# A change to a kernel

A Trainium2 kernel in raw Bass. Each change is traced through the code before it is run; then its result is given, and at the end why.

## The inputs

From the reference program:

~~~python
D_MODEL = 1024
BATCH = 1
SEQ = 128
DEPTH = 1
DEC_BATCH = 1
DEC_SEQ = 512
PAST_LEN = 128
GRID_W = 64
MIX_W = D_MODEL
LRU_W = MIX_W // 2
LRU_BLOCKS = 8
LRU_BS = LRU_W // LRU_BLOCKS
LRU_CONV = 4
LRU_PAD_L = 2
LRU_PAD_R = 1
RGLRU_C = 8.0
GLA_W = MIX_W - LRU_W
GLA_HEADS = 4
GLA_DV = GLA_W // GLA_HEADS
GLA_DK = GLA_DV // 2
GLA_QK = GLA_HEADS * GLA_DK
GLA_RANK = 16
GLA_TAU = 16.0
GLA_CHUNK = 64
N_GROUPS = 4
EXP_PER_GROUP = 4
N_EXPERTS = N_GROUPS * EXP_PER_GROUP
TOP_K_IN_GROUP = 2
D_EXPERT = 256
EPS = 1e-6
IN_SIZES = (LRU_W, LRU_W, GLA_QK, GLA_QK, GLA_W, GLA_W, 2 * GLA_RANK)
IN_SPLITS = tuple(int(s) for s in np.cumsum(IN_SIZES)[:-1])
IN_COLS = int(sum(IN_SIZES))
kernel_name = "hybrid_lru_gla_hmoe_diffusion_step"
~~~

The reference program's inputs, by name, type and shape:

~~~text
x_prompt: float32 [1, 128, 1024]
x_sample: float32 [1, 512, 1024]
state_lru: float32 [1, 1, 2, 512]
state_gla: float32 [1, 1, 2, 4, 64, 128]
c: float32 [1, 1024]
c_ctx: float32 [1024]
ada_w: float32 [1, 1024, 6144]
ada_b: float32 [1, 6144]
norm1_g: float32 [1, 1024]
w_in: float32 [1, 1024, 2592]
conv_w: float32 [1, 4, 512]
conv_b: float32 [1, 512]
lru_wr: float32 [1, 2, 8, 64, 64]
lru_br: float32 [1, 2, 512]
lru_wi: float32 [1, 2, 8, 64, 64]
lru_bi: float32 [1, 2, 512]
lru_lam: float32 [1, 2, 512]
gla_wg: float32 [1, 2, 16, 256]
gla_bg: float32 [1, 2, 256]
gla_norm_g: float32 [1, 128]
w_out: float32 [1, 1024, 1024]
norm2_g: float32 [1, 1024]
router_gw: float32 [1, 1024, 4]
router_gb: float32 [1, 4]
router_ew: float32 [1, 1024, 16]
router_eb: float32 [1, 16]
exp_w13: float32 [1, 16, 1024, 512]
exp_w2: float32 [1, 16, 256, 1024]
final_g: float32 [1024]
~~~

## The kernel

This version passes the check below. Parts that the changes do not touch are left out, as marked.

~~~python
from contextlib import ExitStack
import concourse.bass as bass
from concourse import mybir
F32 = mybir.dt.float32
I32 = mybir.dt.int32
U32 = mybir.dt.uint32
ALU = mybir.AluOpType
ACT = mybir.ActivationFunctionType
AX = mybir.AxisListType
P = 128
EPS = 1e-6
GRID_W = 64
# ... lines 13 to 15 left out
def hybrid_step(nc, x_prompt, x_sample, state_lru, state_gla, c, c_ctx, ada_w, ada_b, norm1_g, w_in,
# ... lines 17 to 19 left out
    D = x_sample.shape[2]
    NS = x_sample.shape[1]
    NP = x_prompt.shape[1]
    N = NS + NP
    KD = D // P
    NT = N // P
# ... lines 26 to 35 left out
    NG = router_gw.shape[2]
    NE = router_ew.shape[2]
# ... lines 38 to 42 left out
    NU = NE + NOV
# ... lines 44 to 52 left out
    xacc_d = nc.dram_tensor("residual_rows", [N, D], F32).ap()
    ctx = ExitStack()
    with ctx:
        def sb(name, shape, dt=F32):
            return ctx.enter_context(nc.sbuf_tensor(name, shape, dt))
        def sem(name):
            return ctx.enter_context(nc.semaphore(name))
        W_WORDS = KD * 512
        wring = sb("wring", [P, 3, W_WORDS])
        xres = sb("xres", [P, NT, D])
# ... lines 63 to 93 left out
        S = tmp[:, o0:o0 + 4 * NST * DV].rearrange("p (g c v) -> p g c v", g=4, c=NST)
# ... lines 95 to 122 left out
        xr = xres[:, 0:3, :]
        ob = xres[:, 3:5, :]
        g2 = tmp[:, 10 * N:10 * N + D]
# ... lines 126 to 128 left out
        block_cols = [0, 1, 2, 4, 5, 6, 7, 9, 10, 11, 14, 15, 12]
# ... lines 130 to 132 left out
        NB = len(block_cols)
        W1 = 3
        def block_loads(u):
            own, wave = block_cols[u], block_cols[u] // NG
# ... lines 137 to 158 left out
        before = sb("before", [P, P])
        mask = sb("mask", [P, 2, P])
        wgb = sb("wgb", [4 * 2 * RANK, 2 * QK])
        wgd = sb("wgd", [P, KD, 2 * RANK])
        hb = sb("hb", [P, 16])
        lam = sb("lam", [P, 6, 8])
        lfin = sb("lfin", [P, 8])
        lfin_t = sb("lfin_t", [8, P])
        dec = sb("dec", [P, 4, NC])
        st = sb("st", [P, 4, NT])
        rw = sb("rw", [P, KD, NG + NE])
        rbias = sb("rbias", [P, NG + NE])
        spaces = {"mid": [4 * N + 2 * D, 10 * N], "end": [14 * N + 5 * D, TMPW], "low": [2 * D + 64, 4 * N]}
        def scratch_of(a, b, space="end"):
            lo, hi = spaces[space]
            assert lo + a * b <= hi
            spaces[space][0] += a * b
            return tmp[:, lo:lo + a * b].rearrange("p (a b) -> p a b", a=a)
        sel_a = scratch_of(2 * NT, P, "mid").rearrange("p (i t) n -> p i t n", i=2)
        rwA = scratch_of(2 * KD, NG + NE, "mid").rearrange("p (s k) n -> p s k n", s=2)
        cb = scratch_of(2, NG + NE, "mid")
        shifted = scratch_of(2, NG + NE, "mid")
        lg = scratch_of(NT, NE + 2 * NG)
        top8 = scratch_of(2 * NT, 8).rearrange("p (a t) e -> p a t e", a=2)
        at8 = scratch_of(2, 8).bitcast(U32)
        le8 = scratch_of(1, 8)[:, 0, :]
        r4 = scratch_of(5, NT * NG).rearrange("p a (t e) -> p a t e", t=NT)
        r16 = scratch_of(3, NT * NE).rearrange("p a (t e) -> p a t e", t=NT)
        csum = scratch_of(NT, NE)
        tok_sel = scratch_of(2, NT * NE)
        th_scr = csum.rearrange("p a b -> p (a b)")[:, 0:NE * NT].rearrange("p (a b) -> p a b", a=NE)
        tok_sel = tok_sel.rearrange("p a (t e) -> p a t e", t=NT)
        gate_sel = scratch_of(2, NT * 2 * NE)
        eid_c = gate_sel.rearrange("p a b -> p (a b)")[:, 0:NOV * NE].rearrange("p (a b) -> p a b", a=NOV)
        gate_sel = gate_sel.rearrange("p a (t h e) -> p a t h e", t=NT, h=2)
        oh_scr = scratch_of(2, NT * NE).rearrange("p a (t e) -> p a t e", t=NT)
        rt2 = scratch_of(6, 2 * NT)
        tok_sum = scratch_of(1, NE)[:, 0, :]
        ov_sel_a = tmp[:, 14 * N:14 * N + 2 * NT * P].rearrange("p (n q) -> p n q", n=2 * NT)
        ov_sel_b = tmp[:, 14 * N + 2 * NT * P:14 * N + 2 * NT * (P + 2 * NOV)].rearrange("p (n q) -> p n q", n=2 * NT)
        rt3 = scratch_of(4, 2 * NT)
        rt = sb("rt", [P, 8, NT])
        xb = rt[:, :, :].rearrange("p a t -> p (a t)")[:, 0:2 * LC].rearrange("p (c s) -> p c s", c=LC)
        numbers = sb("numbers", [P, P])
        tokid = sb("tokid", [P, NT])
        thresholds = sb("thresholds", [P, NT])
        cnt = sb("cnt", [P, 6, NE])
        eidf = sb("eidf", [P, NOV + 1])
        eidi = sb("eidi", [P, NOV + 1], I32)
        slot_tok = sb("slot_tok", [P, NU], I32)
        ordi = sb("ordi", [P, NE], I32)
        FIN, FAR = 1024, 4096
        coded = scratch_of(2, NU, "low")
        prompt = scratch_of(1, NU, "low")[:, 0, :]
# ... lines 213 to 218 stand in the diff
        in_wave = scratch_of(NW, NE, "low")
        wave_of = scratch_of(1, NE, "low")[:, 0, :]
        cap_of = scratch_of(1, NE, "low")[:, 0, :]
        ordf = scratch_of(1, NE, "low")[:, 0, :]
        tok_table = scratch_of(1, NE, "low")[:, 0, :]
        tok_rows = scratch_of(1, NE, "low")[:, 0, :]
        wave_scr = scratch_of(NW, NE, "low")
        gate_scr = scratch_of(2, NW * NE).rearrange("p h (w e) -> p h w e", w=NW)
        un = scratch_of(5, NE, "mid")
        ov_idx = sb("ov_idx", [P, 4], I32)
        ov_num = sb("ov_num", [P, 2])
        ps = ctx.enter_context(nc.psum_tensor("ps", [P, 3, 1024], F32))
        ms = ctx.enter_context(nc.psum_tensor("ms", [P, 2, 512], F32))
        aside = {"ad2": 0, "aT2": 1, "ad3": 0, "aT3": 1, "ad0": 0, "ad1": 1, "aT0": 0, "aT1": 1, "adx": 0, "aTx": 1}
        turned_keys = [f"kT{g}" for g in range(4)]
        turned_heads = {f"oT{t}": t % 2 for t in range(NT)}
        order = [("xT4", "D"), ("xT5", "A"), ("xT6", "D"), ("xT7", "D"), ("ad2", "A"), ("xT0", "A"), ("aT2", "D"), ("xT1", "A"),
                 ("xT2", "A"), ("xT3", "D")]
        order += [("ad3", "A"), ("aT3", "D"), ("ad0", "A"), ("ad1", "A"), ("aT0", "D"), ("aT1", "D"), ("xl0", "A"), ("adx", "A"),
                  ("aTx", "D"), ("xl1", "A"), ("xl2", "A")]
        n_head = len(order)
        modulations = [2, 3, 0, 1, "x"] + list(range(4, 12))
        def gates_order(ch):
            return [(f"lr{ch}{s}{w}", "A") for s in range(2) for w in range(2)]
        def adaln(*js):
            return [(f"ad{j}", "A") for j in js]
        def turned(*js):
            return [(f"aT{j}", "D") for j in js]
        order += gates_order(0) + [("xl3", "A")] + gates_order(1)
        order += adaln(4, 5) + [("gd", "A"), ("k0", "A")]
        order += [(f"g{g}", "A") for g in range(4)] + turned(4, 5) + [("k1", "A")] + gates_order(2) + gates_order(3)
        order += [("q0", "A"), ("q1", "A")] + adaln(6, 7)
        order += [("v0", "A")] + turned(6, 7) + [("v1", "A")] + adaln(8, 9)
        order += [("v2", "A")] + turned(8, 9) + [("v3", "A")] + adaln(10, 11) + [("v4", "A")] + turned(10, 11)
        for g in range(4):
            order += [(f"kT{g}", "A"), (f"at{g}0", "D"), (f"at{g}1", "D"), (f"og{g}", "A"), (f"kvA{g}", "D"), (f"kvB{g}", "D")]
        for t in range(4):
            order += [(f"yl{t}", "A"), (f"o{t}", "D")] + [(f"oT{t - 1}", "D")] * (t > 0)
        order += [("o4", "D"), ("oT3", "D")]
        for t in range(NT):
            order += [(f"hh{t - 1}", "A")] * (t > 0) + [(f"mx{t}", "D")] + [(f"oT{NT - 1}", "D")] * (t == 0)
        order += [(f"hh{NT - 1}", "A")]
        ring = [name for name, _ in order if name not in aside and name not in turned_keys and name not in turned_heads]
        ring.remove("og0")
        ring.insert(ring.index("kvB0") + 1, "og0")
        ring = ring[:ring.index("o4")] + ["mx0", "o4"]
        for t in range(NT - 1):
            ring += [f"mx{t + 1}", f"hh{t}"]
        ring += [f"hh{NT - 1}"]
        place = {name: n for n, name in enumerate(ring)}
        made = {name: n + 1 for n, (name, _) in enumerate(order)}
        for g in range(4):
            at_og = made[f"og{g}"]
# ... lines 272 to 279 left out
        def product(name):
# ... lines 281 to 284 left out
            return ms[:, aside[name], :] if name in aside else ps[:, place[name] % RING, :]
# ... lines 286 to 363 left out
        x1_out = sem("x1_out")
        decoded = sem("decoded")
        xr_in = [sem(f"xr_in{i}") for i in range(3)]
        back_out = [sem(f"back_out{i}") for i in range(3)]
        z_half = sem("z_half")
# ... lines 369 to 405 left out
        y_taken = sem("y_taken")
        moe_done = sem("moe_done")
        ov = {n: sem("ov_" + n) for n in ("tok", "w", "gx", "xT", "xg", "hid", "silu", "act", "aT", "at", "y", "g2", "yg", "z", "sq", "root", "rec", "fin", "out", "made", "sel",
# ... lines 409 to 444 left out
        def _(sp):
# ... lines 446 to 452 left out
            def load_tile(name, i):
                dst = wring[:, slot_of[name], :].rearrange("p (k n) -> p k n", k=KD)
                sp.wait_ge(product_ready, made[tiled[name][0][i]])
                cols = slice(i * P, (i + 1) * P)
                sp.dma_start(dst[:, :, cols], source[name][:, :, cols]).then_inc(tile_in[i], 16)
# ... lines 458 to 532 left out
            for t in range(NT):
# ... lines 534 to 549 left out
                sp.dma_start(xacc_d[t * P:(t + 1) * P, :], xres[:, t, :]).then_inc(x1_out, 16)
# ... lines 551 to 572 left out
            with sp.If(n_over > 0):
                with sp.Fori(0, NOV) as i:
                    with sp.If(n_over > i):
# ... lines 576 to 579 left out
                        sp.sem_inc(ov_turns, 1)
# ... lines 581 to 583 left out
        def _(pool):
            n_chain = [0]
            def link(ins):
                n_chain[0] += 1
                ins.then_inc(pool_chain, 1)
                pool.wait_ge(pool_chain, n_chain[0])
            nc.gpsimd.memset(eps[:, :], EPS).then_inc(eps_set, 1)
            nc.gpsimd.memset(cs[:, :, :], 0.0).then_inc(cs_zero, 1)
            nc.gpsimd.memset(gd[:, 0:KD * 32], 0.0).then_inc(cs_zero, 1)
            link(nc.gpsimd.memset(ident[:, :], 0.0))
            nc.gpsimd.affine_select(out=ident[:, :], in_=ident[:, :], compare_op=ALU.not_equal, fill=1.0, base=0,
                                    pattern=[[-1, P]], channel_multiplier=1).then_inc(consts, 1)
            nc.gpsimd.memset(zero[:, :], 0.0)
            nc.gpsimd.memset(wgb[:, :], 0.0)
            link(nc.gpsimd.memset(ones[:, :], 1.0))
            nc.gpsimd.memset(lruw[:, :, :, :, :].rearrange("p w s c n -> p (w s c n)"), 0.0).then_inc(consts, 1)
            nc.gpsimd.memset(xlp[:, :, 0:PADS].rearrange("p c (r w) -> p c r w", w=PAD)[:, :, :, 0:2], 0.0)
            nc.gpsimd.memset(xlp[:, :, 0:PADS].rearrange("p c (r w) -> p c r w", w=PAD)[:, :, :, PAD - 1:PAD], 0.0)
            nc.gpsimd.memset(xlp[:, :, PADS:PADS + 2], 0.0)
            nc.gpsimd.memset(xlp[:, :, XLP - 1:XLP], 0.0).then_inc(xlp_zero, 1)
            nc.gpsimd.affine_select(out=before[:, :], in_=ones[:, :], compare_op=ALU.is_gt, fill=0.0, base=0,
                                    pattern=[[1, P]], channel_multiplier=-1)
            nc.gpsimd.affine_select(out=mask[:, 0, :], in_=ones[:, :], compare_op=ALU.is_ge, fill=0.0, base=0,
                                    pattern=[[1, P]], channel_multiplier=-1)
            link(nc.gpsimd.affine_select(out=mask[:, 1, :], in_=ones[:, :], compare_op=ALU.is_ge, fill=0.0, base=0,
                                         pattern=[[-1, P]], channel_multiplier=1))
            link(nc.gpsimd.memset(mask[0:CHUNK, 0, CHUNK:P], 0.0))
            link(nc.gpsimd.memset(mask[CHUNK:P, 1, 0:CHUNK], 0.0))
            nc.gpsimd.iota(numbers[:, :], pattern=[[1, P]], base=0, channel_multiplier=0, allow_small_or_imprecise_dtypes=True)
            nc.gpsimd.iota(thresholds[:, :], pattern=[[P, NT]], base=0, channel_multiplier=0, allow_small_or_imprecise_dtypes=True)
            nc.gpsimd.memset(slot_tok[:, :], 0)
            nc.gpsimd.iota(tokid[:, :], pattern=[[P, NT]], base=-N, channel_multiplier=1, allow_small_or_imprecise_dtypes=True) \
                .then_inc(consts, 1)
            wait_taken(pool, "g3")
            link(nc.gpsimd.memset(gd[:, :], 1.0))
            nc.gpsimd.memset(gd[:, :].rearrange("p (c i) -> p c i", i=CHUNK)[:, :, 0:1], 0.0).then_inc(scan_mask, 1)
            pool.wait_ge(lru_done, 2)
            nc.gpsimd.memset(attb[:, :], 0.0)
            nc.gpsimd.memset(tmp[:, 8 * N:12 * N], 0.0).then_inc(att_zero, 1)
            wait_taken(pool, "q1")
            for g in range(4):
                r = 3 * (g % 2)
                last = CHUNK - 1 if g % 2 == 0 else 0
                pool.wait_ge(exps, g + 1)
                nc.gpsimd.tensor_tensor(gt[:, r + 2, :], gt[:, r + 2, :], kk[:, g // 2, :], ALU.mult).then_inc(kd_ready, 1)
                link(nc.gpsimd.tensor_copy(dec[:, g, :], qin[:, g, :].rearrange("p (c i) -> p c i", i=CHUNK)[:, :, last]))
                nc.gpsimd.tensor_tensor(qin[:, g, :], qin[:, g, :], q[:, g // 2, :], ALU.mult).then_inc(qin_ready, 1)
            def rows_at(col):
                return bass.IndirectOffsetOnAxis(ap=col.bitcast(U32), axis=0)
            def gather(u):
                b = u % 3
                e = block_cols[u]
                if u >= 3:
                    pool.wait_ge(x_turned, u - 2)
                pool.indirect_dma_start(gx[:, b, :], None, h2_d[:, :], rows_at(slot_tok[:, e:e + 1]),
                                        bounds_check=N - 1, oob_is_err=False).then_inc(gx_in[b], 16)
            def gather_residual(u):
                e = block_cols[u]
                if u >= 3:
                    pool.wait_ge(back_out[u % 3], 16 * (u // 3))
                if u in (10, 11):
# ... lines 645 to 657 stand in the diff
                pool.indirect_dma_start(y_sample[0], rows_at(out_row[:, 0, e:e + 1]), ob[:, u % 2, :], None,
                                        bounds_check=NS - 1, oob_is_err=False).then_inc(rows_done[u % 2], 16)
                pool.indirect_dma_start(y_prompt[0], rows_at(out_row[:, 1, e:e + 1]), ob[:, u % 2, :], None,
                                        bounds_check=NP - 1, oob_is_err=False).then_inc(rows_done[u % 2], 16)
            def all_landed():
                for i in range(3):
                    pool.wait_ge(back_out[i], 16 * ((NB - i + 2) // 3))
                for i in range(2):
                    pool.wait_ge(rows_done[i], 32 * (NB - W1) // 2)
            pool.wait_ge(routed, 1)
            for i in range(2):
                pool.wait_ge(h2_out[i], 16 * ((NT - i + 1) // 2))
# ... lines 670 to 678 stand in the diff
                if u + 4 < NB:
                    gather(u + 4)
                if u > W1:
# ... lines 682 to 690 stand in the diff
            pool.wait_ge(moe_done, 1)
            n_over = pool.value_load(eidi[0:1, NOV:NOV + 1], min_val=0, max_val=NOV)
            with pool.If(n_over > 0):
                all_landed()
                with pool.Fori(0, NOV) as i:
                    with pool.If(n_over > i):
                        pool.wait_ge(ov["tok"], i + 1)
                        pool.sem_inc(ov_turns, 1)
                        pool.indirect_dma_start(gx[:, 0, :], None, h2_d[:, :], rows_at(ov_idx[:, 0:1]),
                                                bounds_check=N - 1, oob_is_err=False).then_inc(ov["gx"], 16)
                        pool.indirect_dma_start(xr[:, 0, :], None, xacc_d[:, :], rows_at(ov_idx[:, 0:1]),
                                                bounds_check=N - 1, oob_is_err=False).then_inc(ov["gx"], 16)
                        pool.wait_ge(ov["fin"], i + 1)
                        pool.sem_inc(ov_turns, 1)
                        pool.indirect_dma_start(xacc_d[:, :], rows_at(ov_idx[:, 1:2]), xr[:, 0, :], None,
                                                bounds_check=N - 1, oob_is_err=False).then_inc(ov["out"], 16)
                        pool.indirect_dma_start(y_sample[0], rows_at(ov_idx[:, 2:3]), ob[:, 0, :], None,
                                                bounds_check=NS - 1, oob_is_err=False).then_inc(ov["out"], 16)
                        pool.indirect_dma_start(y_prompt[0], rows_at(ov_idx[:, 3:4]), ob[:, 0, :], None,
                                                bounds_check=NP - 1, oob_is_err=False).then_inc(ov["out"], 16)
                        pool.wait_ge(ov["out"], (i + 1) * 48)
                        pool.sem_inc(ov_turns, 1)
                    pool.nop()
            all_landed()
        @block.scalar
        def _(act):
            A = nc.scalar.activation
            n_chain = [0]
            def chain(ins):
                n_chain[0] += 1
                ins.then_inc(act_chain, 1)
            def settle():
                act.wait_ge(act_chain, n_chain[0])
            def ready(name):
                act.wait_ge(product_ready, made[name])
                return product(name)
            for n in range(len(sm_parts) // 2, len(sm_parts)):
                act.dma_start(*small_part(n)).then_inc(small_in, 16)
            act.dma_start(adab_in, ada_b.rearrange("a (m n) -> (a m) n", n=P)).then_inc(small_in, 16)
            def root(t):
                A(st[:, 2, t:t + 1], st[:, 0, t:t + 1], ACT.Sqrt, bias=eps[:, 0:1], scale=1 / D).then_inc(x_roots, 1)
            act.wait_ge(eps_set, 1)
            A(st[:, 3, 0:1], eps[:, 0:1], ACT.Sqrt)
            for t in (0, 2, 3, 4):
                act.wait_ge(x_in[t], 16)
                A(junk[:, t, :], xres[:, t, :], ACT.Square, accum_out=st[:, 0, t:t + 1]).then_inc(sums, 1)
                act.wait_ge(sums, t if t else 1)
                root(t)
                if t == 0:
                    act.wait_ge(first_square, 1)
                    root(1)
            A(st[:, 3, 1:2], eps[:, 0:1], ACT.Silu)
            act.wait_ge(cs_zero, 1)
# ... lines 744 to 930 left out
            def square(t, half):
                act.wait_ge(x1_half, 2 * t + half + 1)
                cols = slice(512 * half, 512 * half + 512)
                chain(A(gd[:, 0:512], xres[:, t, cols], ACT.Square, accum_out=st[:, 1 + 2 * half, t:t + 1]))
# ... lines 935 to 959 left out
            A(xgT[:, 0, KD // 2:, :].rearrange("p k n -> p (k n)"), ps[:, 0, 512:D], ACT.Copy).then_inc(x_taken, 1)
            silu_of(0)
            def row_roots(u):
                for h in range(2):
                    act.wait_ge(z_half, 2 * u + h + 1)
                    cols = slice(512 * h, 512 * h + 512)
                    A(sq[:, cols], xr[:, u % 3, cols], ACT.Square, accum_out=un[:, h, u:u + 1]).then_inc(z_sum, 1)
                    if h == 0:
                        act.wait_ge(z_sum, 3 * (u - W1) + 1)
                        A(un[:, 2, u:u + 1], un[:, 0, u:u + 1], ACT.Identity, bias=eps[:, 0:1], scale=1 / D).then_inc(z_sum, 1)
                act.wait_ge(z_sum, 3 * (u - W1) + 3)
                A(un[:, 3, u:u + 1], un[:, 1, u:u + 1], ACT.Sqrt, bias=un[:, 2, u:u + 1], scale=1 / D).then_inc(z_root, 1)
            for u in range(NB):
                if u + 1 < NB:
                    silu_of(u + 1)
                if u >= W1:
                    row_roots(u)
            n_over = act.value_load(eidi[0:1, NOV:NOV + 1], min_val=0, max_val=NOV)
            act.sem_inc(moe_done, 1)
            with act.If(n_over > 0):
                with act.Fori(0, NOV) as i:
                    with act.If(n_over > i):
# ... lines 982 to 984 left out
                        A(sq[:, :], xr[:, 0, :], ACT.Square, accum_out=un[:, 0, 0:1]).then_inc(ov["sq"], 1)
# ... lines 986 to 988 left out
                        act.sem_inc(ov_turns, 1)
                    act.nop()
        @block.tensor
        def _(pe):
# ... lines 993 to 1147 left out
            for g in range(4):
# ... lines 1149 to 1157 left out
                for t in range(NT):
                    cols = slice(t * P, (t + 1) * P)
                    for hh in range(2):
                        rows_h = slice(hh * DK, (hh + 1) * DK)
                        i = mm(dsts[hh][:, cols], gt[rows_h, r + 1, cols], gt[rows_h, r, cols], start=True, stop=True)
# ... lines 1163 to 1197 left out
            def attend(t):
                dst = start(f"o{t}")
                cols = slice(t * P, (t + 1) * P)
                for tt in range(HEADS // 2):
                    outs_of = [slice(hh * 512 + tt * DV, hh * 512 + (tt + 1) * DV) for hh in range(2)]
                    for hh in range(2):
                        mm(dst[:, outs_of[hh]], att[:, 2 * tt + hh, cols], v[:, t, (2 * tt + hh) * DV:(2 * tt + hh + 1) * DV],
# ... lines 1205 to 1310 left out
            mm(ps[:, 1, 512:512 + NE], ones[:, :], csum[:, NT - 1, :], start=True, stop=True, skip_group_check=True).then_inc(counted, 1)
            table(NT - 1)
            def gates_by_place():
                pe.wait_ge(gates_placed, 1)
                for n in range(2 * NT):
                    i = mm(ps[:, 1, 544:544 + 2 * NE], sel_a[:, n // NT, n % NT, :],
# ... lines 1317 to 1319 left out
            def turn_x(u):
# ... lines 1321 to 1324 left out
                for k in range(KD):
                    i = nc.tensor.transpose(ps[:, 0, k * P:(k + 1) * P], step_of(gx[:, u % 3, :], k), ident[:, :])
# ... lines 1327 to 1329 left out
            def hidden(u, ks):
# ... lines 1331 to 1343 left out
                for k in ks:
                    if u == 0 and k == KD // 2:
                        pe.wait_ge(x_taken, 1)
                    if shared is None:
                        i = mm(ms[:, b, :], xgT[:, b, k, :], e13[load_slot[own]][:, k, :], start=(k == 0), stop=(k == KD - 1))
                        continue
# ... lines 1350 to 1355 left out
            def turn_a(u):
# ... lines 1357 to 1360 left out
                for k in range(DC):
                    i = nc.tensor.transpose(ps[:, 1, k * P:(k + 1) * P], act_sb[:, b, :].rearrange("p (n k) -> p k n", k=DC)[:, k, :], ident[:, :])
                i.then_inc(a_turned, 1)
            def output(u):
# ... lines 1365 to 1370 left out
                for half in range(2):
                    if u:
                        pe.wait_ge(y_taken, 2 * u - 1 + half)
                    cols = slice(half * 512, (half + 1) * 512)
                    for k in range(DC):
                        if shared is None:
                            i = mm(ps[:, 2, cols], aT[:, b, k, :], e2[load_slot[own]][:, k, cols], start=(k == 0), stop=(k == DC - 1))
                            continue
                        for r in range(0, P, 32):
                            w = e2[load_slot[own if r < CAP else shared]]
                            i = mm(ps[r:r + 32, 2, cols], aT[:, b, k, r:r + 32], w[:, k, cols], start=(k == 0), stop=(k == DC - 1),
# ... lines 1382 to 1387 left out
            for u in range(NB):
                if u + 1 < NB:
                    hidden(u + 1, range(0, KD // 2))
                turn_a(u)
                if u + 2 < NB:
                    turn_x(u + 2)
                if u + 1 < NB:
# ... lines 1395 to 1398 left out
            with pe.If(n_over > 0):
# ... lines 1400 to 1403 left out
                with pe.Fori(0, NOV) as i:
                    with pe.If(n_over > i):
                        pe.wait_ge(ov["gx"], (i + 1) * 32)
                        for k in range(KD):
                            m = nc.tensor.transpose(ps[:, 0, k * P:(k + 1) * P], step_of(gx[:, 0, :], k), ident[:, :])
# ... lines 1409 to 1415 left out
                        for k in range(DC):
                            m = nc.tensor.transpose(ps[:, 1, k * P:(k + 1) * P], act_sb[:, 0, :].rearrange("p (n k) -> p k n", k=DC)[:, k, :], ident[:, :])
                        m.then_inc(ov["aT"], 1)
                        pe.wait_ge(ov["at"], i + 1)
                        for half in range(2):
                            for k in range(DC):
                                m = mm(ps[:, 2, half * 512:(half + 1) * 512], aT[:, 0, k, :], e2[0][:, k, half * 512:(half + 1) * 512],
# ... lines 1423 to 1425 left out
                        pe.sem_inc(ov_turns, 1)
                    pe.nop()
        @block.vector
        def _(dve):
            V = nc.vector
            tt_, ts_, stt = V.tensor_tensor, V.tensor_scalar, V.scalar_tensor_tensor
# ... lines 1432 to 1437 left out
            def link(ins):
                chain(ins)
                settle()
# ... lines 1441 to 1446 left out
            for t in range(NT):
                dve.wait_ge(x_roots, t + 1)
                link(V.reciprocal(st[:, 1, t:t + 1], st[:, 2, t:t + 1]))
                ts_(xhat[:, t, :], xres[:, t, :], st[:, 1, t:t + 1], None, ALU.mult).then_inc(xhat_ready, 1)
# ... lines 1451 to 1462 left out
            def first_scale(j):
# ... lines 1464 to 1466 left out
                for s in range(2):
                    i = stt(A1[:, a:a + 4, s], mod[:, KD + a:KD + a + 4, s], 1.0, smT[:, N1 + a:N1 + a + 4], ALU.add, ALU.mult)
# ... lines 1469 to 1473 left out
            def take_xT(k):
                src = ready(f"xT{k}")
                ts_(hT[:, k, 0:NS], src[:, 0:NS], A1[:, k, 0:1], None, ALU.mult)
                ts_(hT[:, k, NS:N], src[:, NS:N], A1[:, k, 1:2], None, ALU.mult).then_inc(took["D"], 1)
            def keep_xT(k):
                V.tensor_copy(hT[:, k, :], ready(f"xT{k}")[:, 0:N]).then_inc(took["D"], 1)
            def scale_xT(k):
                wait_taken(dve, f"xT{k}")
                ts_(hT[:, k, 0:NS], hT[:, k, 0:NS], A1[:, k, 0:1], None, ALU.mult)
                ts_(hT[:, k, NS:N], hT[:, k, NS:N], A1[:, k, 1:2], None, ALU.mult) \
# ... lines 1484 to 1492 left out
            link(ts_(lam[:, 2, :], lam[:, 1, :], 2.0, None, ALU.add))
# ... lines 1494 to 1496 left out
            link(ts_(lam[:, 4, :], lam[:, 3, :], 1 / 17, 1 / 15, ALU.mult, ALU.add))
            for n in (13, 11, 9, 7, 5, 3, 1):
                link(tt_(lam[:, 4, :], lam[:, 4, :], lam[:, 3, :], ALU.mult))
                link(ts_(lam[:, 4, :], lam[:, 4, :], 1 / n, None, ALU.add))
            link(tt_(lam[:, 4, :], lam[:, 4, :], lam[:, 2, :], ALU.mult))
            link(ts_(lam[:, 5, :], smT[:, LAM:LAM + 8], 0.0, None, ALU.min))
            link(stt(lam[:, 5, :], lam[:, 4, :], -2.0, lam[:, 5, :], ALU.mult, ALU.add))
            chain(ts_(lam[:, 3, :], lam[:, 5, :], RGLRU_C / 2, None, ALU.mult))
            ts_(lam[:, 4, :], lam[:, 5, :], -RGLRU_C / 4, None, ALU.mult).then_inc(lam_ready, 1)
# ... lines 1506 to 1519 left out
            dve.sem_inc(xb_ready, 1)
            def shift_rows():
                dve.wait_ge(product_ready, made["xl3"])
                for k in range(1, KD, 2):
                    ts_(hT[:, k, 0:NS], hT[:, k, 0:NS], mod[:, k, 0:1], None, ALU.add)
                    i = ts_(hT[:, k, NS:N], hT[:, k, NS:N], mod[:, k, 1:2], None, ALU.add)
                i.then_inc(hT_ready, 1)
            M = XLP - 3
            def convolve(ch):
# ... lines 1529 to 1536 left out
                link(ts_(cacc[:, 0:M], xlp[:, ch, 0:M], cw(0), smT[:, CB + ch:CB + ch + 1], ALU.mult, ALU.add))
                link(stt(cacc[:, 0:M], xlp[:, ch, 1:M + 1], cw(1), cacc[:, 0:M], ALU.mult, ALU.add))
                link(stt(cacc[:, 0:M], xlp[:, ch, 2:M + 2], cw(2), cacc[:, 0:M], ALU.mult, ALU.add))
                grid = (lambda ap, j: ap[:, j:j + PADS].rearrange("p (r w) -> p r w", w=PAD)[:, :, 0:GRID_W])
                chain(stt(xc[:, ch, 0:NS].rearrange("p (r w) -> p r w", w=GRID_W), grid(xlp[:, ch, :], 3), cw(3), grid(cacc, 0),
                          ALU.mult, ALU.add))
                stt(xc[:, ch, NS:N], xlp[:, ch, PADS + 3:XLP], cw(3), cacc[:, PADS:M], ALU.mult, ALU.add).then_inc(conv_ready, 1)
            def gate_input(ch):
                dve.wait_ge(conv_ready, ch + 1)
                for s in range(2):
                    j = (ch % 2) * 2 + s
                    wait_taken(dve, f"lr{ch}{s}1")
                    chain(stt(ix[:, j, :], ix[:, j, :], 1.0, xc[:, ch, :], ALU.add, ALU.mult))
            def recur(h):
                for ch in (2 * h, 2 * h + 1):
                    for s in range(2):
                        j = (ch % 2) * 2 + s
                        dve.wait_ge(lru_sqrt, 4 * h + j + 1)
                        link(stt(tau[:, j, :], av[:, j, :], 1.0, tau[:, j, :], ALU.add, ALU.mult))
# ... lines 1556 to 1569 left out
            def cumulate():
                for g in range(4):
                    dve.wait_ge(zlog, g + 1)
                    link(stt(bcum[:, g, :], bcum[:, g, :], 0.0, softp[:, g, :], ALU.min, ALU.subtract))
# ... lines 1574 to 1592 left out
            def modulation():
                add_bias(2 * KD, 6 * KD)
                for s in range(2):
                    chain(V.tensor_copy(A2[:, 4 * s + 0, :], mod[:, 2 * KD:3 * KD, s]))
                    chain(stt(A2[:, 4 * s + 1, :], mod[:, 4 * KD:5 * KD, s], 1.0, smT[:, N2:N2 + KD], ALU.add, ALU.mult))
# ... lines 1598 to 1633 left out
            def carry(g):
# ... lines 1635 to 1642 left out
                for a, b in zip(seq[:-1], seq[1:]):
                    after = S[:, g, state_slot(s, b), :]
                    i = stt(after, state, dec[:, g, a:a + 1], kv(a, src, 0), ALU.mult, ALU.add)
# ... lines 1646 to 1653 left out
                stt(sfin[:, g, :], after, dec[:, g, b:b + 1], kv(b, src, SC), ALU.mult, ALU.add).then_inc(took["D"], 1)
# ... lines 1655 to 1690 left out
            def gated_o(t):
                m = mixT[:, LC:, t * P:(t + 1) * P]
                stt(m, ready(f"oT{t}")[:, 0:512].rearrange("p (h n) -> p h n", h=HEADS), smT[:, GN:GN + 1], m,
# ... lines 1694 to 1718 left out
            def residual(t, half):
                seq = 0 if t < ST else 1
                cols = slice(512 * half, 512 * half + 512)
                if half == 0:
                    dve.wait_ge(rows_in[seq], 16 * 4)
                    dve.wait_ge(mx_half, t + 1)
                    link(tt_(mtmp[:, cols], product(f"mx{t}")[:, cols], rows[seq][0][:, cols], ALU.mult))
                else:
                    tt_(mtmp[:, cols], ready(f"mx{t}")[:, cols], rows[seq][0][:, cols], ALU.mult).then_inc(took["D"], 1)
# ... lines 1728 to 1730 left out
                tt_(xres[:, t, cols], xres[:, t, cols], mtmp[:, cols], ALU.add).then_inc(x1_half, 1)
            def scaled_rows(t, half):
                seq = 0 if t < ST else 1
                cols = slice(512 * half, 512 * half + 512)
# ... lines 1735 to 1737 left out
                chain(tt_(h2[:, t % 2, cols], xres[:, t, cols], rows[seq][1][:, cols], ALU.mult))
            def normed_rows(t):
                dve.wait_ge(roots, 1 + t)
                link(V.reciprocal(rt[:, 2, t:t + 1], rt[:, 1, t:t + 1]))
                stt(h2[:, t % 2, :], h2[:, t % 2, :], rt[:, 2, t:t + 1], rows[0 if t < ST else 1][2], ALU.mult, ALU.add).then_inc(h2_ready, 1)
            def by_group(ap):
                return ap.rearrange("p (g e) -> p g e", g=NG)
            def choose(t):
# ... lines 1746 to 1750 left out
                link(stt(lg[:, t, 0:NE + NG], ms[:, 0, t * (NG + NE):(t + 1) * (NG + NE)], rt[:, 2, t:t + 1], cb[:, seq, :],
# ... lines 1752 to 1763 left out
                chain(ts_(rt3[:, 0, :].rearrange("p (i t) -> p t i", i=2)[:, t, :], at8[:, 1, 0:2], 1.0, None, ALU.mult))
# ... lines 1765 to 1768 left out
                chain(ts_(tok_sel[:, :, t, :], r16[:, 0:2, t, :], tokid[:, t:t + 1], None, ALU.mult))
# ... lines 1770 to 1797 left out
            def name_experts(waves):
                link(tt_(wave_scr[:, waves, :], in_wave[:, waves, :],
                         numbers[:, 0:NE].rearrange("p (a e) -> p a e", a=1).to_broadcast([P, waves.stop - waves.start, NE]), ALU.mult))
                cols = slice(NG * waves.start, NG * waves.stop)
                link(V.tensor_reduce(ordf[:, cols], wave_scr[:, waves, :].rearrange("p w (g e) -> p (w g) e", e=EG), AX.X, ALU.add))
                V.tensor_copy(ordi[:, cols], ordf[:, cols]).then_inc(ordered, 1)
            def first_wave():
                link(stt(by_group(wave_scr[:, 0, :]), by_group(ms[:, 1, 384:384 + NE]), float(EG), place_in_group, ALU.mult, ALU.add))
# ... lines 1806 to 1808 left out
            def later_waves():
                dve.wait_ge(counted, 1)
                link(V.tensor_copy(cnt[:, 0, :], ps[:, 1, 512:512 + NE]))
                link(stt(by_group(load_key), by_group(cnt[:, 0, :]), float(EG), place_in_group, ALU.mult, ALU.add))
                link(stt(load_key, load_key, 1.0, in_wave[:, 0, :], ALU.add, ALU.subtract))
                link(ts_(in_wave[:, 2, :], in_wave[:, 0, :], -1.0, 1.0, ALU.mult, ALU.add))
# ... lines 1815 to 1817 left out
                link(stt(wave_scr[:, 0, :], in_wave[:, 0, :], float(FAR), load_key, ALU.mult, ALU.add))
# ... lines 1819 to 1823 left out
                link(stt(wave_of, in_wave[:, 2, :], 2.0, in_wave[:, 1, :], ALU.mult, ALU.add))
                link(stt(wave_of, in_wave[:, 3, :], 3.0, wave_of, ALU.mult, ALU.add))
                link(ts_(cap_of, in_wave[:, 1, :], float(P - CAP), float(CAP), ALU.mult, ALU.add))
            def fill_shared(wave, dst_rows, src_rows):
                src = shared_col[wave]
                for b, c in enumerate(block_cols[u] for u in range(NB) if block_cols[u] // NG == wave):
# ... lines 1830 to 1833 left out
            def tok_place(rows, c):
                return slot_tok[rows, c:c + 1]
# ... lines 1836 to 1867 left out
            link(stt(tok_table, ms[:, 1, 256:256 + NE], float(N), tok_sum, ALU.add, ALU.add))
            by_wave(tok_rows[:, 0:NG], tok_table, slice(0, 1), wave_scr[:, 0:1, :])
            chain(V.tensor_copy(slot_tok[0:CAP, 0:NG], tok_rows[0:CAP, 0:NG]))
# ... lines 1871 to 1874 left out
            V.tensor_copy(xgT[:, 0, 0:KD // 2, :].rearrange("p k n -> p (k n)"), ps[:, 0, 0:512]).then_inc(first_taken, 1)
            by_wave(tok_rows[:, NG:NE], tok_table, slice(1, NW), wave_scr[:, 1:NW, :])
            link(V.tensor_copy(slot_tok[:, NG:NE], tok_rows[:, NG:NE]))
# ... lines 1878 to 1888 left out
            link(stt(rt3[:, 1, :], rt3[:, 0, :], float(NW), unit, ALU.add, ALU.subtract))
            link(stt(rt3[:, 1, :], over, 0.0, rt3[:, 1, :], ALU.is_ge, ALU.mult))
# ... lines 1891 to 1899 left out
            link(ts_(rt[:, 2, :], rt[:, 0, :], 1.0, None, ALU.add))
# ... lines 1901 to 1905 left out
            def decode(units, step):
                code, scr = coded[:, 0, units], coded[:, 1, units]
                step(V.tensor_copy(back_row[:, units], code))
                step(ts_(scr, code, float(FIN), -float(FAR), ALU.is_ge, ALU.mult))
                step(stt(out_row[:, 0, units], code, float(FAR - FIN), scr, ALU.add, ALU.add))
                step(ts_(scr, code, float(FIN + NS), -float(FAR), ALU.is_ge, ALU.mult))
                step(stt(out_row[:, 1, units], code, float(FAR - FIN - NS), scr, ALU.add, ALU.add))
                step(ts_(prompt[:, units], slot_tok[:, units], float(NS), None, ALU.is_ge))
# ... lines 1914 to 1917 left out
                link(V.tensor_reduce(dst, scr, AX.X, ALU.add))
            def take_x(u):
                dve.wait_ge(x_turned, u + 1)
                if u >= 2:
                    dve.wait_ge(hid, u - 1)
                V.tensor_copy(xgT[:, u % 2, :, :].rearrange("p k n -> p (k n)"), ps[:, 0, :]).then_inc(x_taken, 1)
            take_x(1)
            dve.wait_ge(gate_table, 1)
            for n in range(2):
                by_wave(gate_last[:, n, 0:NE], ps[:, 1, 544 + n * NE:544 + (n + 1) * NE], slice(0, NW), gate_scr[:, n, :, :])
            for wave in shared_col:
                link(fill_shared(wave, gate_place, gate_place))
            link(stt(coded[:, 0, 0:NE], slot_last[:, 0:NE], float(FIN), slot_tok[:, 0:NE], ALU.mult, ALU.add))
            def count_units(part):
                if part == 0:
                    link(tt_(cnt[:, 5, :], cnt[:, 0, :], cap_of, ALU.subtract))
                    full_units(cnt[:, 1, :], cnt[:, 5, :], ALU.is_gt, NE, th_scr[:, 0:NE, :])
                    link(V.tensor_tensor_scan(cnt[:, 2, :], ones[:, 0:NE], cnt[:, 1, :], 0.0, ALU.mult, ALU.add))
                    link(tt_(cnt[:, 3, :], cnt[:, 2, :], cnt[:, 1, :], ALU.subtract))
                elif part == 1:
                    pick(base, across(cnt[:, 3, :]))
                    full_units(beyond, over, ALU.is_ge, 2 * NT, th_scr[:, 0:2 * NT, :])
                    link(stt(pos, beyond, -float(P), over, ALU.mult, ALU.add))
                    link(ts_(pos, pos, float(P), None, ALU.add))
                    link(tt_(base, base, beyond, ALU.add))
                    link(stt(unit, beyond, 1.0, base, ALU.min, ALU.mult))
                    link(ts_(unit, unit, -1.0, None, ALU.add))
                elif part == 2:
                    link(tt_(eid_c[:, :, :], cnt[:, 2, :].rearrange("p (a e) -> p a e", a=1).to_broadcast([P, NOV, NE]),
                             numbers[:, 0:NOV].rearrange("p (n a) -> p n a", a=1).to_broadcast([P, NOV, NE]), ALU.is_le))
                    link(V.tensor_reduce(eidf[:, 0:NOV], eid_c[:, :, :], AX.X, ALU.add))
                    link(ts_(eidf[:, 0:NOV], eidf[:, 0:NOV], float(NE - 1), None, ALU.min))
                    link(V.tensor_copy(eidf[:, NOV:NOV + 1], cnt[:, 2, NE - 1:NE]))
                    link(V.tensor_copy(eidi[:, :], eidf[:, :]))
            def activate(u):
                b = u % 2
                dve.wait_ge(silu, u + 1)
                if u >= 2:
                    dve.wait_ge(a_turned, u - 1)
                e = block_cols[u]
                stt(act_sb[:, b, :], sact[:, b, :], slot_gate[:, e:e + 1], ms[:, b, DE:2 * DE], ALU.mult, ALU.mult).then_inc(act_ready, 1)
            def take_a(u):
                b = u % 2
                dve.wait_ge(a_turned, u + 1)
                if u >= 2:
                    dve.wait_ge(y_done, 2 * (u - 1))
                V.tensor_copy(aT[:, b, :, :].rearrange("p k n -> p (k n)"), ps[:, 1, 0:DE]).then_inc(a_taken, 1)
            def row_gates(u):
                e = block_cols[u]
                if u:
                    dve.wait_ge(z_half, 2 * u)
                link(stt(g2, rows[1][3], prompt[:, e:e + 1], rows[0][3], ALU.mult, ALU.add))
            def add_rows(u):
# ... lines 1971 to 1981 stand in the diff
                if u == W1:
                    dve.wait_ge(fg_in, 16)
                if u >= W1 + 2:
# ... lines 1985 to 1990 stand in the diff
                take_a(u)
                row_gates(u)
                if u + 2 < NB:
                    take_x(u + 2)
                if u > W1:
                    norm_rows(u - 1)
                if u + 1 < NB:
                    activate(u + 1)
                add_rows(u)
                count_units(u)
            norm_rows(NB - 1)
            dve.wait_ge(moe_done, 1)
            n_over = dve.value_load(eidi[0:1, NOV:NOV + 1], min_val=0, max_val=NOV)
            with dve.If(n_over > 0):
                def each(col, n):
                    return col.rearrange("p (c a) -> p c a", a=1).to_broadcast([P, 2 * NT, n])
                def rows_of(row, n):
                    return row.rearrange("p (a n) -> p a n", a=1).to_broadcast([P, 2 * NT, n])
                tt_(ov_sel_a[:, :, :], rows_of(numbers[:, :], P), each(pos, P), ALU.is_equal).then_inc(ov["made"], 1)
                tt_(ov_sel_b[:, :, NOV:2 * NOV], rows_of(numbers[:, 0:NOV], NOV), each(unit, NOV), ALU.is_equal) \
                    .then_inc(ov["made"], 1)
                dve.wait_ge(ov["made"], 2)
                ts_(rt3[:, 3, :], rt3[:, 2, :], float(FIN), None, ALU.mult).then_inc(ov["made"], 1)
                dve.wait_ge(ov["made"], 3)
                tt_(rt3[:, 3, :].rearrange("p (i t) -> p i t", i=2), rt3[:, 3, :].rearrange("p (i t) -> p i t", i=2),
                    tokid[:, :].rearrange("p (a t) -> p a t", a=1).to_broadcast([P, 2, NT]), ALU.add).then_inc(ov["made"], 1)
                dve.wait_ge(ov["made"], 4)
                tt_(ov_sel_b[:, :, 0:NOV], ov_sel_b[:, :, NOV:2 * NOV], each(rt3[:, 3, :], NOV), ALU.mult).then_inc(ov["made"], 1)
                dve.wait_ge(ov["made"], 5)
                tt_(ov_sel_b[:, :, NOV:2 * NOV], ov_sel_b[:, :, NOV:2 * NOV], each(rt[:, 6:8, :].rearrange("p i t -> p (i t)"), NOV),
                    ALU.mult).then_inc(ov["sel"], 1)
                dve.wait_ge(ov["tab"], 1)
                units = slice(NE, NU)
                n_made = [5]
                def step(ins):
                    n_made[0] += 1
                    ins.then_inc(ov["made"], 1)
                    dve.wait_ge(ov["made"], n_made[0])
                step(V.tensor_copy(slot_gate[:, units], ms[:, 1, NOV:2 * NOV]))
                step(ts_(coded[:, 0, units], ms[:, 1, 0:NOV], float(N), None, ALU.add))
                step(ts_(coded[:, 1, units], coded[:, 0, units], float(FIN), -float(FIN), ALU.is_ge, ALU.mult))
                step(tt_(slot_tok[:, units], coded[:, 0, units], coded[:, 1, units], ALU.add))
                decode(units, step)
                for i in range(2):
                    dve.wait_ge(rows_done[i], 32 * (NB - W1) // 2)
                with dve.Fori(0, NOV) as i:
                    with dve.If(n_over > i):
                        V.tensor_copy(ov_num[:, 0:1], slot_gate[:, bass.ds(i + NE, 1)])
                        V.tensor_copy(ov_num[:, 1:2], prompt[:, bass.ds(i + NE, 1)])
                        V.tensor_copy(ov_idx[:, 1:2], back_row[:, bass.ds(i + NE, 1)])
                        V.tensor_copy(ov_idx[:, 2:3], out_row[:, 0, bass.ds(i + NE, 1)])
                        V.tensor_copy(ov_idx[:, 3:4], out_row[:, 1, bass.ds(i + NE, 1)])
                        V.tensor_copy(ov_idx[:, 0:1], slot_tok[:, bass.ds(i + NE, 1)]).then_inc(ov["tok"], 1)
                        dve.wait_ge(ov["tok"], i + 1)
                        stt(g2, rows[1][3], ov_num[:, 1:2], rows[0][3], ALU.mult, ALU.add).then_inc(ov["g2"], 1)
                        dve.wait_ge(ov["xT"], i + 1)
                        V.tensor_copy(xgT[:, 0, :, :].rearrange("p k n -> p (k n)"), ps[:, 0, :]).then_inc(ov["xg"], 1)
                        dve.wait_ge(ov["silu"], i + 1)
                        stt(act_sb[:, 0, :], sact[:, 0, :], ov_num[:, 0:1], ms[:, 0, DE:2 * DE], ALU.mult, ALU.mult).then_inc(ov["act"], 1)
                        dve.wait_ge(ov["aT"], i + 1)
                        V.tensor_copy(aT[:, 0, :, :].rearrange("p k n -> p (k n)"), ps[:, 1, 0:DE]).then_inc(ov["at"], 1)
                        dve.wait_ge(ov["g2"], i + 1)
                        dve.wait_ge(ov["y"], i + 1)
                        tt_(g2, ps[:, 2, :], g2, ALU.mult).then_inc(ov["yg"], 1)
                        dve.wait_ge(ov["yg"], i + 1)
                        dve.wait_ge(ov["gx"], (i + 1) * 32)
                        tt_(xr[:, 0, :], xr[:, 0, :], g2, ALU.add).then_inc(ov["z"], 1)
# ... lines 2058 to 2060 left out
                        stt(ob[:, 0, :], xr[:, 0, :], un[:, 4, 0:1], fing, ALU.mult, ALU.mult).then_inc(ov["fin"], 1)
                        dve.wait_ge(ov["out"], (i + 1) * 48)
                        dve.sem_inc(ov_turns, 1)
# ... lines 2064 to 2086 left out
~~~

## The check

Each version is built for the chip and then run in the instruction-level simulator with its race detector on. The run must end, and the outputs must be finite and agree with the reference within bounds. A version can fail by a data race, a semaphore race, a deadlock, NaN or inf, wrong values, a read of memory that it has not written, or a refusal by the build. The simulator fills memory that was never written with NaN and refuses most reads of bytes that still belong to an earlier tile. The race detector takes semaphore waits and drains, with what follows from them, as order. Queue order serves between TensorE's matmuls and transposes, except in the row-tile case below; on another engine it does not order a compute instruction's write after an earlier compute instruction's read, whatever the distance. It also counts as data races, when nothing orders them, two engines on one PSUM bank and 32-partition quadrant, reads included; two matmuls from different row tiles of one tiling mode into one bank and quadrant; and two Pool instructions in which different Q7 cores both read or both write the same 16 partitions, the cores being counted from each operand's start partition. A wait on an engine's compute instruction covers its earlier compute instructions. Most reads of SBUF or PSUM bytes last written under another tensor's name are refused, padding included.

## Change 1, to the kernel above

~~~diff
--- before.py
+++ after.py
@@ -213,6 +213,7 @@
         gate_last = scratch_of(2, NU, "low")
         slot_gate, slot_last = gate_last[:, 0, :], gate_last[:, 1, :]
         back_row = sb("back_row", [P, NU], I32)
+        last_row = sb("last_row", [P, NE], I32)
         out_row = scratch_of(2, NU, "low").bitcast(I32)
         load_key = scratch_of(1, NE, "low")[:, 0, :]
         key_end = scratch_of(1, NG, "low")[:, 0, :]
@@ -645,13 +646,13 @@
                     pool.wait_ge(back_out[(u - 2) % 3], 16 * ((u - 2) // 3 + 1))
                 if u >= 3 + W1:
                     pool.wait_ge(normed, u - 3 - W1 + 1)
-                pool.indirect_dma_start(xr[:, u % 3, :], None, xacc_d[:, :], rows_at(slot_tok[:, e:e + 1]),
+                pool.indirect_dma_start(xr[:, u % 3, :], None, xacc_d[:, :], rows_at(last_row[:, e:e + 1]),
                                         bounds_check=N - 1, oob_is_err=False).then_inc(xr_in[u % 3], 16)
             def put_back(u):
                 e = block_cols[u]
                 pool.wait_ge(z_half, 2 * u + 2)
                 pool.indirect_dma_start(xacc_d[:, :], rows_at(back_row[:, e:e + 1]), xr[:, u % 3, :], None,
-                                        bounds_check=N - 1, oob_is_err=False).then_inc(back_out[u % 3], 16)
+                                        bounds_check=N - 1, oob_is_err=False, compute_op=ALU.add).then_inc(back_out[u % 3], 16)
             def give_out(u):
                 e = block_cols[u]
                 pool.wait_ge(normed, u - W1 + 1)
@@ -670,9 +671,6 @@
             gather(0)
             gather(1)
             gather(2)
-            pool.wait_ge(x1_out, 16 * NT)
-            gather_residual(0)
-            gather_residual(1)
             pool.wait_ge(routed, 2)
             gather(3)
             for u in range(NB):
@@ -682,9 +680,10 @@
                     give_out(u - 1)
                 if u == 0:
                     pool.wait_ge(decoded, 1)
+                    pool.wait_ge(x1_out, 16 * NT)
                 if u + 1 < NB:
                     put_back(u)
-                if u + 2 < NB:
+                if W1 <= u + 2 < NB:
                     gather_residual(u + 2)
             give_out(NB - 1)
             put_back(NB - 1)
@@ -1971,11 +1970,18 @@
                 for h in range(2):
                     cols = slice(512 * h, 512 * h + 512)
                     dve.wait_ge(y_done, 2 * u + h + 1)
+                    if u < W1:
+                        if h == 0:
+                            dve.wait_ge(x1_out, 16 * NT)
+                        tt_(xr[:, u % 3, cols], ps[:, 2, cols], g2[:, cols], ALU.mult).then_inc(y_taken, 1)
+                        dve.sem_inc(z_half, 1)
+                        continue
                     tt_(g2[:, cols], ps[:, 2, cols], g2[:, cols], ALU.mult).then_inc(y_taken, 1)
                     dve.wait_ge(y_taken, 2 * u + h + 1)
                     if h == 0:
-                        dve.wait_ge(xr_in[u % 3], 16 * (u // 3 + 1))
-                    tt_(xr[:, u % 3, cols], xr[:, u % 3, cols], g2[:, cols], ALU.add).then_inc(z_half, 1)
+                        dve.wait_ge(xr_in[u % 3], 16 * (u // 3))
+                    stt(xr[:, u % 3, cols], xr[:, u % 3, cols], slot_last[:, block_cols[u]:block_cols[u] + 1], g2[:, cols],
+                        ALU.mult, ALU.add).then_inc(z_half, 1)
             def norm_rows(u):
                 dve.wait_ge(z_root, u - W1 + 1)
                 link(V.reciprocal(un[:, 4, u:u + 1], un[:, 3, u:u + 1]))
@@ -1985,6 +1991,8 @@
                     dve.wait_ge(rows_done[u % 2], 32 * ((u - W1) // 2))
                 stt(ob[:, u % 2, :], xr[:, u % 3, :], un[:, 4, u:u + 1], fing, ALU.mult, ALU.mult).then_inc(normed, 1)
             activate(0)
+            link(ts_(coded[:, 1, 0:NE], slot_last[:, 0:NE], -float(FAR), float(FAR), ALU.mult, ALU.add))
+            link(tt_(last_row[:, :], coded[:, 1, 0:NE], slot_tok[:, 0:NE], ALU.add))
             decode(slice(0, NE), link)
             dve.sem_inc(decoded, 1)
             for u in range(NB):
~~~

### Trace

1. The diff, in order.
 - New SBUF tensor `last_row`, [P, NE], I32, which is 64 bytes a partition with NE = 16.
 - `gather_residual` indexes `xacc_d` by `last_row` instead of `slot_tok`.
 - `put_back` gains `compute_op=ALU.add` on its scatter into `xacc_d`.
 - Pool drops the early `x1_out` wait with `gather_residual(0)` and `(1)`.
 - Pool waits on `x1_out` at u == 0. Residual gathers start at block 3.
 - `add_rows`: for u < 3 the product goes straight into `xr[:, u % 3, cols]`, with `y_taken` on the instruction and `z_half` raised by `dve.sem_inc`. For u >= 3 the `xr_in` count becomes `16 * (u // 3)` and an `stt` scales the residual by `slot_last`.
 - Vector builds `last_row` before `decode`, using `coded[:, 1, 0:NE]` as scratch.

2. `last_row` values. The first instruction gives 4096 - 4096 * slot_last: 0 for a last slot, 4096 otherwise. The second adds `slot_tok`. With N = 640, a last slot keeps its token and any other lands at 4096 or above, past `bounds_check=N - 1`. An empty slot has token N and last flag 0, so it is skipped as well. Both instructions go through `link`, and `decoded` is raised after that. Pool waits on `decoded` at u = 0, and the first use of `last_row` is `gather_residual(3)` in trip u = 1. The name is written before it is read, and columns 0 to 15 cover every entry of `block_cols`.

3. Is the scratch still in use? `coded[:, 1, 0:NE]` is rewritten by `decode` as `scr`, after the link on the `last_row` add. `coded[:, 0, ...]` is untouched. Closed.

4. Counts on `xr_in`. Gathers run for blocks 3 to 12. Block 3 is the first on slot 0 and needs 16 * 1; block 5 needs 16 on slot 2; block 6 needs 32; block 12 needs 16 * 4, from blocks 3, 6, 9 and 12. All agree. Each gather waits for `back_out[u % 3]` at `16 * (u // 3)`: block 3 waits for 16, block 6 for 32. `put_back` still runs once for every block, so those counts hold.

5. Can skipped rows hold NaN? For block 3, a row that is not last keeps block 0's `y * g2` in slot 0, multiplied by 0 and added to g2. Blocks 0, 1 and 2 write all 128 rows and both halves, so the bytes are initialised, under the `xres` name throughout. Empty slots were already carried through the product and residual sum before the change; the values added are of the same kind.

6. Arithmetic. A token that is not finished in its unit has z = g2 times y, and the scatter adds that to the residual in DRAM. A token at its last unit reads the accumulated row and forms the complete sum; its `back_row` is `slot_tok` + 1024, out of bounds, so it is not added twice. With two experts per token at most one accumulate hits a row before the final read. The waits that placed the final read after the earlier store are kept: block 3 after `put_back(0)`, and blocks 10 and 11 with their extra wait on block u - 2. The Trainium skill's page on DMA assigns accumulate to the GpSimd path and warns about concurrent accesses to the same bytes; `x1_out` at its full count precedes the first accumulate, and the rows of different put-backs are distinct. The overflow loop gathers a full residual and stores the full sum plainly, after `all_landed()`, which stays consistent.

7. May Vector overwrite `xr` at u = 0 while `xres` is being stored? `dve.wait_ge(x1_out, 16 * NT)` asks for all five DMAs, 80, before the first write. Scalar's squares of `xres` feed `roots`, which Vector waited for in `normed_rows`. SP issues the stores after earlier residual work, so nothing printed shows them needing Vector's block loop. Closed, with no deadlock visible.

8. Who now announces that `xr` is written? For u = 0, h = 0: wait `y_done` 1, issue `tt_` into `xr[:, 0, 0:512]` with `y_taken`, then `dve.sem_inc(z_half, 1)`. For h = 1: wait `y_done` 2, issue `tt_` into `xr[:, 0, 512:1024]`, then `dve.sem_inc(z_half, 1)`. There is no wait on `y_taken` between the write and the increment; the `continue` skips the one in the old path. Per the PSUM page of the Trainium skill, a sequencer-only instruction waits for earlier ones to be dispatched, not completed, and a trailing increment of that kind is no completion signal.

9. Does another wait cover the write for Pool? `put_back(0)` has `pool.wait_ge(z_half, 2)` and then a DMA that reads all of `xr[:, 0, :]`. The other Pool waits by then are `routed`, `decoded`, `x1_out`, `back_out` and `x_turned`. `decoded` was raised before `add_rows(0)`. `gather(4)` needs `x_turned` 2, which concerns transposes of block 1, before output 0 is taken. `y_taken` goes to the tensor engine's output for the next block, which the printed Pool waits do not require. So the second half's Vector write and the scatter's read of the same bytes have no order. Blocks 1 and 2 repeat it with `z_half` 4 and 6.

10. Does `row_gates(u + 1)` suffer too? It waits `z_half` 2, then rewrites `g2`, which the last `tt_` reads. `count_units(0)`, `(1)` and `(2)` lie between and contain `link`s; a wait on a later Vector instruction covers the earlier `tt_`. That write-after-read closes, including for block 3. These links come after the `sem_inc`, so they do nothing for Pool.

11. Does the mixture of increments disturb `z_half` values? Six come from `sem_inc` before block 3's instruction increments, with links between, so `row_roots(3)` still waits for 7 and 8 properly. `y_taken` still rises twice per block. No semaphore race appears here.

12. Operands. `slot_last[:, e:e + 1]` is an fp32 pointer scalar in SBUF, the PSUM product is the only PSUM input, and `last_row` grows SBUF by 64 bytes. Nothing points to a refusal.

13. Weighing: indices, counts and arithmetic hold. The remaining fault is the `z_half` increment detached from the `xr` write, met at block 0 by `put_back(0)`. The missing order exists on every schedule, so a data race report is expected. The residual doubt is whether the standalone increment is modelled as following completion of earlier Vector work, which the Trainium skill contradicts.

Verdict before the run: it fails with a data race (chance of passing: 17 in 100).

### Result

The version failed with a data race.

~~~text
RaceCondition: Single-core race (core 0)
READ(xres) without proper synchronization with prior op WRITE(xres) which is DVE instruction #486, but this READ is only synchronized with DVE instructions through #483. The current op is SDMA packets on SWDGE queue 0 (qPoolDynamic) engines 0,1,2,3,4,5,6,7,8,9,10,11,12,13,14,15 (#5 on engine 0).
Prior Instruction I-4631 : DVE TensorTensor wait:S[x1_out]>=80 out=[dt.float32@xres_set:[[5120, 128], [1, 512]]] in=[dt.float32@ps_set+2048:[[3072, 128], [1, 512]], dt.float32@tmp_set+6400:[[15623, 128], [1, 512]]] op=AluOpType.mult  update:S[y_taken]++1
Current Instruction I-674 :  PL DMACopy out=[dt.float32@residual_rows_set:[[1024, 640], [1, 1024]]] in=[dt.float32@xres_set:[[5120, 128], [1, 1024]], dt.uint32@back_row_set:[[29, 128], [1, 1]], R[Pool_val_639_672]] queue=qPoolDynamic mode=Copy oob_is_err=False cce_op=AluOpType.add single_packet=False ant_dge_precooked=False  update:S[back_out0]+=16
~~~

## Trying a fix

Steps 8 and 9 found this fault. I-674 is `put_back(0)`, reading `xr[:, 0, :]`; I-4631, DVE #486, writes its first half (ps_set+2048 is `ps[:, 2, 0:512]`), while Pool's order reaches only #483. The first half is therefore exposed as well as the second that step 9 names.

~~~diff
--- before.py
+++ after.py
@@ -1975,4 +1975,5 @@
                             dve.wait_ge(x1_out, 16 * NT)
                         tt_(xr[:, u % 3, cols], ps[:, 2, cols], g2[:, cols], ALU.mult).then_inc(y_taken, 1)
+                        dve.wait_ge(y_taken, 2 * u + h + 1)
                         dve.sem_inc(z_half, 1)
                         continue
~~~

Vector now waits for `y_taken` at `2 * u + h + 1`, which only the completed product can supply, before it raises `z_half`. That orders both halves of blocks 0 to 2 before `put_back`. Counts, space and the tensor engine's waits stay as they were, and the older path already used this wait. The remaining risk is a fault hidden behind the first, most likely in the accumulating scatter or in the rows that `last_row` skips; the traced waits and values make it the smaller chance. Chance of passing: 84 in 100.

The patched version passed the check.

The run confirms that waiting for `y_taken` before each `sem_inc` orders both product halves before `put_back`; the patched version was not run on a chip. The patch cures the fault and keeps the change. No run tested either half alone. Vector gives up issuing past a product of blocks 0 to 2 while it is in flight. A `y_taken` wait in `put_back` for those blocks might be another place to mend; it was not run.

## Why change 1 failed

The deciding rule is the one cited in step 8: a sequencer instruction waits for earlier engine instructions to be dispatched, not completed. Before the change the increment of `z_half` was attached to the `tt_` that wrote `xr`, so its arrival meant that the write had completed. On a chip the detached increment could let stale bytes be scattered into the residual; this was not run there.

The trace in hindsight. The forecast was right. Step 8 decided it by finding no `y_taken` wait before `dve.sem_inc(z_half, 1)`, and step 9 followed it to `put_back(0)`. One detail of step 9 is false, without effect on the verdict: its list of Pool waits before `put_back(0)` names `back_out`, but with `W1 <= u + 2` the first wait on `back_out` comes in `gather_residual(3)` in trip u = 1. The list also leaves out `h2_out`, whose waits come before `gather(0)`. Step 9 concludes only for "the second half's Vector write"; the first half, which the message reports, is equally uncovered. The report settles step 13's doubt: the checker does not take the standalone increment as completion. The patched version keeps the rest of the change, and its pass agrees with the index, count and arithmetic findings of steps 2 to 6. Nothing printed shows whether the overflow loop ran, so the pass may say nothing of that part of step 6. Step 7's view of SP's stores rested partly on left-out lines.

To carry over. When a change moves a semaphore increment off the instruction that writes a buffer into a standalone `sem_inc`, check that a wait covering that instruction's completion, through its own increment or that of a later compute instruction on the same engine, or an explicit drain of that engine, stands before it, or that the consumer has such a wait of its own. Check this for every part that the consumer reads.
